# A change to a kernel

A Trainium2 kernel in raw Bass. Each change is traced through the code before it is run; then its result is given, and at the end why.

## The inputs

From the reference program:

~~~python
D_MODEL = 2048
BATCH = 1
SEQ = 256
DEPTH = 1
D_CONV = 512
N_CONV_GROUPS = 4
D_ATT = 1024
N_HEADS = 8
HEAD_DIM = 128
D_CFM = 512
N_CFM_GROUPS = 4
D_MIX = D_CONV + D_ATT + D_CFM
D_IN = 3 * D_CONV + 3 * D_ATT + 2 * D_CFM
SHORT_CONV_W = 3
CFM_CONV_W = 31
MOBA_BLOCK = 256
MOBA_TOPK = 3
Q_CHUNK = 64
N_GROUPS = 4
EXPERTS_PER_GROUP = 8
N_EXPERTS = N_GROUPS * EXPERTS_PER_GROUP
TOPK_IN_GROUP = 2
D_EXPERT = 512
ROW_BLOCK = 128
EPS = 1e-6
NEG = -1e30
kernel_name = 'hymba_parallel_conv_moba_conformer_hmoe'
_drawn_inputs = setup_inputs
def setup_inputs(seed: int = 0) -> dict:
    key = jax.random.key(seed)
    ks = jax.random.split(key, 20)
    L, D = DEPTH, D_MODEL
    def nrm(k, shape, scale):
        return jax.random.normal(k, shape, jnp.float32) * scale
    return {
        'x': nrm(ks[0], (BATCH, SEQ, D), 1.0),
        'norm1_g': 1.0 + nrm(ks[1], (L, D), 0.01),
        'w_in': nrm(ks[2], (L, D, D_IN), D ** -0.5),
        'conv_a_w': nrm(ks[3], (L, SHORT_CONV_W, D_CONV), SHORT_CONV_W ** -0.5),
        'conv_c_w': nrm(ks[4], (L, CFM_CONV_W, D_CFM), CFM_CONV_W ** -0.5),
        'conv_c_b': nrm(ks[5], (L, D_CFM), 0.01),
        'ln_c_g': 1.0 + nrm(ks[6], (L, D_CFM), 0.01),
        'ln_c_b': nrm(ks[7], (L, D_CFM), 0.01),
        'w_out': nrm(ks[8], (L, D_MIX, D), D_MIX ** -0.5),
        'norm2_g': 1.0 + nrm(ks[9], (L, D), 0.01),
        'router_g_w': nrm(ks[10], (L, D, N_GROUPS), D ** -0.5),
        'router_g_b': nrm(ks[11], (L, N_GROUPS), 0.01),
        'router_e_w': nrm(ks[12], (L, D, N_EXPERTS), D ** -0.5),
        'router_e_b': nrm(ks[13], (L, N_EXPERTS), 0.01),
        'w_gate': nrm(ks[14], (L, N_EXPERTS, D, D_EXPERT), D ** -0.5),
        'w_up': nrm(ks[15], (L, N_EXPERTS, D, D_EXPERT), D ** -0.5),
        'w_down': nrm(ks[16], (L, N_EXPERTS, D_EXPERT, D), D_EXPERT ** -0.5),
        'final_g': 1.0 + nrm(ks[17], (D,), 0.01),
    }
def setup_inputs(seed=0):
    import zlib
    import numpy as np
    out = dict(_drawn_inputs(seed))
    spreads = {}
    factors = {'norm1_g': 2.909,
     'conv_c_b': 3.441,
     'ln_c_g': 14.004,
     'ln_c_b': 49.054,
     'norm2_g': 3.218,
     'router_g_b': 8.883,
     'router_e_b': 19.693,
     'final_g': 180.779}
    for name, (base, spread) in spreads.items():
        noise = np.random.default_rng([zlib.crc32(name.encode()), seed]).standard_normal(out[name].shape)
        drawn = base * np.exp(spread * noise) if base else spread * noise
        out[name] = __import__('jax').numpy.asarray(drawn.astype(out[name].dtype))
    for name, factor in factors.items():
        out[name] = (out[name] * factor).astype(out[name].dtype)
    return out
~~~

## The kernel

This version passes the check below. Parts that the changes do not touch are left out, as marked.

~~~python
from contextlib import ExitStack
import concourse.bass as bass
from concourse import mybir
ALU = mybir.AluOpType
ACT = mybir.ActivationFunctionType
AX = mybir.AxisListType
F32 = mybir.dt.float32
F32R = mybir.dt.float32r
BF16 = mybir.dt.bfloat16
I32 = mybir.dt.int32
U32 = mybir.dt.uint32
P = 128
S = 256
T = S // P
D = 2048
C = D // P
NB = 512
J = NB // P
# ... lines 19 to 21 left out
GROUPS, PER_GROUP = 4, 8
# ... lines 23 to 29 stand in the diff
CM = C // STAGES
# ... lines 31 to 39 left out
QUARTERS = 4
BLOCKS = D // NB
# ... lines 42 to 51 left out
PIECE = C * NB // 2
# ... lines 53 to 58 left out
RETURNS = 2 * BLOCKS
# ... lines 60 to 65 left out
def hybrid_moe_program(nc, a, out):
    with ExitStack() as ctx:
        def sb(name, shape, dt=F32):
            return ctx.enter_context(nc.sbuf_tensor(name, shape, dt))
        def sem(name):
            return ctx.enter_context(nc.semaphore(name))
        x_tok = sb("x_tok", [P, T, D])
        with ExitStack() as early:
            bias_d = early.enter_context(nc.sbuf_tensor("bias_d", [P, 3 * P], F32))
# ... lines 75 to 84 stand in the diff
        with ExitStack() as early:
            h_both = early.enter_context(nc.sbuf_tensor("h_both", [P, C * 2 * S], F32R))
            stage = [early.enter_context(nc.sbuf_tensor(f"stage{m}", [P, CW], F32)) for m in range(STAGES)]
            w_hi = [early.enter_context(nc.sbuf_tensor(f"w_hi{i}", [P, CW], F32R)) for i in range(PARTS)]
            w_lo = [early.enter_context(nc.sbuf_tensor(f"w_lo{i}", [P, CW], F32R)) for i in range(PARTS)]
        ring = [sb(f"ring{k}", [P, PIECE]) for k in range(EARLY)]
# ... lines 91 to 102 left out
        def u3(at, a_, b_, pat="p (a b) -> p a b"):
# ... lines 104 to 115 left out
        sqT = u3(HC0, J, S)
        hcT, zT = u3(HC0, J, HCW), u3(Z0, J, ZC)
        xvT, bgT = u3(Q0, J, S), u3(K0, J, S)
        logits = u3(TMP0, HALF_HEADS, SOFT)
        hiddenT = sb("hiddenT", [P, J * W_ROWS])
        gates_now = sb("gates_now", [P, T, P])
# ... lines 122 to 128 stand in the diff
        y_rows = sb("y_rows", [P, HD])
# ... lines 130 to 132 left out
        before = sb("before", [P, P])
        g1 = sb("g1", [P, C])
# ... lines 135 to 141 stand in the diff
        gidx = sb("gidx", [P, T, GW], U32)
        eidx = sb("eidx", [P, T, GW], U32)
# ... lines 144 to 150 stand in the diff
        root_row = sb("root_row", [P, 24])[:, 0:1]
        pos = sb("pos", [P, T, E])
        crowd_mask = sb("crowd_mask", [P, E])
        crowd_now = sb("crowd_now", [P, T, E])
# ... lines 155 to 167 stand in the diff
        ring += [zone_u[:, k * PIECE:(k + 1) * PIECE] for k in range(RING - EARLY)]
        final_w = ring[FINAL_SLOT][:, 0:D]
        sorted_rows = sb("sorted_rows", [P, (C + 1) * SLOTS])
        x_sorted = sorted_rows[:, 0:C * SLOTS].rearrange("p (c n) -> p c n", c=C)
        x_sorted_pad = sorted_rows[:, C * SLOTS:C * SLOTS + P]
        lent_piece = sorted_rows[:, PIECE:2 * PIECE]
        yT_hi, yT_lo = (z[:, :].rearrange("p (c s) -> p c s", c=C) for z in (y_hi, y_lo))
        def x_of(z, t, c):
            return x_split[:, z, t, c // CM, c % CM, :]
# ... lines 177 to 183 left out
        bank = [ctx.enter_context(nc.psum_tensor(f"bank{i}", [P, NB], F32)) for i in range(8)]
# ... lines 185 to 212 left out
        index_ready = sem("index_ready")
        places_done = sem("places_done")
        sums_done = sem("sums_done")
        places_saved = sem("places_saved")
# ... lines 217 to 247 left out
        y_act = sem("y_act")
# ... lines 249 to 269 left out
        tables_ready = sem("tables_ready")
# ... lines 271 to 276 left out
        win_ready = sem("win_ready")
# ... lines 278 to 282 left out
        y_dve = sem("y_dve")
# ... lines 284 to 287 left out
        scattered = sem("scattered")
# ... lines 289 to 308 left out
        SS, MS, RT_, RSTD = col(0, 2), col(2, 2), col(4, 2), col(6, 2)
# ... lines 310 to 312 left out
        SLOT = small[:, 48:52]
        KOV, NONE = small[:, 52:52 + OVER], small[:, 52 + OVER:52 + 2 * OVER]
        UPPER = slice(W_ROWS, 2 * W_ROWS)
# ... lines 316 to 325 left out
        def expert_pieces(e):
            gate, up, down = (a[n][0][bass.ds(e, 1)].rearrange("e (p x) n -> p (e x n)", p=P)
# ... lines 328 to 330 left out
        HALF = (slice(0, PART), slice(PART, PIECE))
# ... lines 332 to 341 left out
        def load(sp, b, chunks, first=0):
            for m, src in list(enumerate(chunks))[first:]:
                if not (isinstance(b, int) and b == 0):
                    sp.wait_ge(lo_made, chunk(4 * b + (m - 4)))
                dst = stage[m][:, :]
                if len(src.shape) == 3:
                    dst = dst.rearrange("p (c n) -> p c n", c=CM)
                sp.dma_start(dst, src).then_inc(w_loaded[m], 16)
        def split_hi(act, b, br, m):
# ... lines 351 to 353 left out
            nc.scalar.activation(w_hi[(br + m) % PARTS][:, :], stage[m][:, :], ACT.Copy).then_inc(hi_made, 1)
        def split_lo(dve, b, br, m):
            i = (br + m) % PARTS
            dve.wait_ge(hi_made, chunk(4 * b + m))
# ... lines 358 to 370 stand in the diff
        assert not {FINAL_SLOT, LEFT_SLOT, OUT_SLOT} & set(CROWD_SLOTS)
        IN_BANK, SECOND_BANK, FIRST_BACK = 0, 7, (1, 3, 6, 0)
        block = ctx.enter_context(nc.Block())
        @block.sync
        def _(sp):
# ... lines 376 to 436 left out
            def load_half(e, k, src, h):
                slot, part = slot_of(e, k), HALF[h]
# ... lines 439 to 459 left out
            sp.wait_ge(in_used, QUARTERS + 2)
# ... lines 461 to 468 stand in the diff
                    src = expert_pieces(e)
# ... lines 470 to 487 left out
            for half in range(2):
                for k in (down_first, down_last):
                    dst, piece = ring[slot_of(E - 1, k)][:, :], src[k]
                    dst, piece = (w.rearrange("p (x n) -> p x n", x=2)[:, :, half * HD:(half + 1) * HD] for w in (dst, piece))
                    sp.dma_start(dst, piece).then_inc(last_loaded[2 * half + k - down_first], 16)
            for k in range(PIECES):
                if slot_of(E - 2, k) == FINAL_SLOT:
                    wait_used(E - 2, k)
# ... lines 496 to 501 stand in the diff
                    sp.dma_start(ring[CROWD_SLOTS[k]][:, :], src).then_inc(crowd_loaded[k], 16)
# ... lines 503 to 525 left out
        def _(pool):
            step = [0]
            def link(ins):
                step[0] += 1
                ins.then_inc(pool_step, 1)
                pool.wait_ge(pool_step, step[0])
# ... lines 532 to 534 left out
            pool.affine_select(out=ident[:, :], in_=ident[:, :], compare_op=ALU.not_equal, fill=1.0,
                               base=0, pattern=[[-1, P]], channel_multiplier=1).then_inc(consts, 1)
            pool.iota(bias_d[:, 0:P], pattern=[[1, P]], base=0, channel_multiplier=-1,
                      allow_small_or_imprecise_dtypes=True)
            link(pool.iota(bias_d[:, P:3 * P], pattern=[[1, 2 * P]], base=-P, channel_multiplier=-1,
                           allow_small_or_imprecise_dtypes=True))
            pool.affine_select(out=bias_d[:, 0:P], in_=bias_d[:, 0:P], compare_op=ALU.is_ge, fill=MASKED,
                               base=0, pattern=[[-1, P]], channel_multiplier=1).then_inc(consts, 1)
            pool.affine_select(out=bias_d[:, P:3 * P], in_=bias_d[:, P:3 * P], compare_op=ALU.is_ge, fill=MASKED,
                               base=P, pattern=[[-1, 2 * P]], channel_multiplier=1).then_inc(consts, 1)
            link(pool.memset(before[:, :], 1.0))
            pool.affine_select(out=before[:, :], in_=before[:, :], compare_op=ALU.is_ge, fill=0.0,
                               base=-1, pattern=[[1, P]], channel_multiplier=-1).then_inc(consts, 1)
            pool.tensor_copy(ones_b[:, :], ones[:, :])
            pool.wait_ge(consts, 5)
            link(pool.tensor_copy(before_b[:, :], before[:, :]))
# ... lines 551 to 561 stand in the diff
            pool.memset(rbias[:, GROUPS:GW], MASKED)
            scale = g2r[:, :, :].rearrange("p b j -> p (b j)").unsqueeze(2)
            pool.tensor_tensor(rw[:, :, 0:GROUPS], rg.rearrange("p (c g) -> p c g", c=C),
                               scale.broadcast_to([P, C, GROUPS]), ALU.mult).then_inc(rw_ready, 1)
            pool.tensor_tensor(rw[:, :, GW:], re.rearrange("p (c g) -> p c g", c=C),
                               scale.broadcast_to([P, C, E]), ALU.mult).then_inc(rw_ready, 1)
# ... lines 568 to 573 left out
        def _(act):
            step = [0]
            def link(ins):
                step[0] += 1
                ins.then_inc(act_step, 1)
                act.wait_ge(act_step, step[0])
# ... lines 580 to 731 left out
            nc.scalar.activation(xT[:, 1, 0:NB // 2], bank[5][:, 0:NB // 2], ACT.Copy).then_inc(xT_half, 1)
# ... lines 733 to 738 left out
            nc.scalar.activation(Q2, DIFF, ACT.Exp).then_inc(gates_exp, 1)
# ... lines 740 to 747 stand in the diff
                nc.scalar.activation(silu_g[:, :], bank[at][0:W_ROWS, :], ACT.Silu,
                                     scale=root_row[0:W_ROWS, :]).then_inc(silu_done, 1)
            def turned_rows(t):
                act.wait_ge(gates_turned, t + 1)
                if not (isinstance(t, int) and t == 0):
                    act.wait_ge(scattered, RETURNS * t)
                nc.scalar.activation(gatesT[:, :], bank[4][:, 0:T * P], ACT.Copy).then_inc(gatesT_ready, 1)
                act.wait_ge(down_used, J * t + J)
                nc.scalar.activation(y_rows[:, 0:NB], bank[4][:, :], ACT.Copy).then_inc(y_act, 1)
            def expert_act(t, at=IN_BANK):
                silu_rows(t, at)
                window(t + 1)
                turned_rows(t)
            def sort_out(c):
                act.wait_ge(sorted_done, c + 1)
                nc.scalar.activation(x_sorted[:, c, :], bank[SORT_BANK[c % len(SORT_BANK)]][:, :], ACT.Copy,
                                     scale=g2[:, c:c + 1]).then_inc(sorted_act, 1)
            for c in range(1, C, 2):
# ... lines 766 to 781 stand in the diff
                                     accum_out=sq_final[:, h, n:n + 1]).then_inc(done, 1)
            def last_squares(half, order):
                for h, tile in order:
                    act.wait_ge(returned, RETURNS * (E - 1) + RETURNS // 2 + 4 * half + 2 * h + tile + 1)
# ... lines 786 to 790 left out
            for z in range(2):
                js = slice(2 * z, 2 * z + 2)
                nc.scalar.activation(silu_j[:, :, js], gate_j[:, :, js], ACT.Silu,
                                     scale=root_row[0:W_ROWS, :]).then_inc(silu_done if z else silu_half, 1)
# ... lines 795 to 831 left out
        def _(dve):
            step = [0]
            def link(ins):
                step[0] += 1
                ins.then_inc(dve_step, 1)
                dve.wait_ge(dve_step, step[0])
# ... lines 838 to 934 left out
            def xv_out(m):
                if m == 1:
# ... lines 937 to 943 left out
                    for i in range(TAPS_A):
                        for j in range(J):
# ... lines 946 to 948 left out
                            else:
                                dve.wait_ge(short_tap, (i - 1) * J + j + 1)
                                ins = V.scalar_tensor_tensor(tmpT[:, j, :], zT[:, j, i:i + S], w, tmpT[:, j, :],
# ... lines 952 to 1065 left out
            def did(ins):
                route[0] += 1
                ins.then_inc(route_step, 1)
                return route[0]
            def after(n):
                dve.wait_ge(route_step, n)
            LAST = BLOCKS - 1
# ... lines 1073 to 1129 left out
            a1 = logits_of(1)
            after(a1)
            a1 = group_max(1)
            a0 = expert_index(0)
            after(a1)
            a1 = group_index(1)
            after(a1)
            a1 = other_group(1)
            mark_later(0)
            after(a1)
            a1 = mask_others(1)
            after(a1)
            a1 = expert_max(1)
            after(a1)
            a1 = expert_index(1)
# ... lines 1145 to 1151 left out
            V.tensor_tensor(DIFF, emax[:, :, 1], emax[:, :, 0], ALU.subtract).then_inc(gates_in, 1)
            after(chosen)
            for t in range(T):
                dve.wait_ge(places_done, t + 1)
                for k in range(2):
                    n[t] = did(V.scalar_tensor_tensor(mine[:, k, t, :], iota_row[:, 0:E], choice(t, k), bank[4 + t][:, 0:E],
                                                      ALU.is_equal, ALU.mult, accum_out=SLOT[:, k * T + t:k * T + t + 1]))
                after(n[t])
                n[t] = did(V.tensor_scalar(pick[:, t, :], iota_row[:, :], SLOT[:, t:t + 1], None, ALU.is_equal))
                after(n[t])
                V.scalar_tensor_tensor(pick[:, t, :], iota_row[:, :], SLOT[:, T + t:T + t + 1],
# ... lines 1163 to 1183 stand in the diff
                    V.tensor_scalar(of[:, t, 0:E], iota_row[:, 0:E], choice(t, 0), first, ALU.is_equal, ALU.mult)
                    n[t] = did(V.tensor_scalar(gate_part[:, t, :], iota_row[:, 0:E], choice(t, 1), second,
                                               ALU.is_equal, ALU.mult))
                for t in range(T):
                    after(n[t])
# ... lines 1189 to 1210 stand in the diff
                link(V.tensor_copy(over_i[:, OVER:2 * OVER], KOV[0:1, :]))
                V.engine_nop().then_inc(tables_ready, 1)
            def made_gates(t):
# ... lines 1214 to 1230 stand in the diff
                dve.wait_ge(root_made, t + 1)
                V.scalar_tensor_tensor(hidden[:, :], bank[at][UPPER, :], root_row[UPPER, :], silu_g[:, :], ALU.mult,
                                       ALU.mult).then_inc(hidden_ready, 1)
            def hidden_back(t):
                dve.wait_ge(hidden_turned, t + 1)
                V.tensor_copy(hiddenT[:, :], bank[2][:, 0:J * W_ROWS]).then_inc(hiddenT_ready, 1)
# ... lines 1237 to 1239 left out
            def upper_rows(t):
                dve.wait_ge(down_used, J * t + J)
                if not (isinstance(t, int) and t == 0):
                    dve.wait_ge(scattered, RETURNS * t)
# ... lines 1244 to 1251 stand in the diff
            a1 = did(V.tensor_tensor(SHARE2, SHARE2, GSUM, ALU.mult))
            after(a1)
            a1 = did(V.reciprocal(SHARE1, SHARE2))
            after(a1)
            a1 = did(V.tensor_tensor(SHARE1, SHARE1, RT_, ALU.mult))
            after(a1)
# ... lines 1258 to 1277 stand in the diff
                return_rows(e - 1, 0, BACK_BANK)
                hidden_rows(e)
                return_rows(e - 1, 1, BACK_BANK)
# ... lines 1281 to 1283 left out
            return_rows(0, 0, FIRST_BACK)
# ... lines 1285 to 1294 stand in the diff
                    n = 2 * half + tile
                    dve.wait_ge(scattered, RETURNS * (E - 1) + 4 * half + i + 1)
                    at = x_tok[:, h, n * NB:(n + 1) * NB]
                    V.scalar_tensor_tensor(at, bank[LAST_BANK[half][i]][:, :], gate_of[:, h, E - 1:E], at, ALU.mult,
                                           ALU.add).then_inc(returned, 1)
            def scale_left(t):
                dve.wait_ge(returned, RETURNS // 2 + RETURNS * (E - 1) + 2 * t + 2)
                V.tensor_tensor(left_scaled[:, t, :], x_tok[:, t, LEFT], final_w[:, LEFT], ALU.mult)
            def final_mean(t):
                dve.wait_ge(fin_squared, 2 * t + 6)
                link(V.tensor_reduce(SS[:, t:t + 1], sq_final[:, t, :], AX.X, ALU.add))
                V.tensor_scalar(MS[:, t:t + 1], SS[:, t:t + 1], 1.0 / D, EPS, ALU.mult, ALU.add).then_inc(fin_ms, 1)
# ... lines 1307 to 1313 left out
            e = E - 1
# ... lines 1315 to 1321 stand in the diff
            for z in range(2):
                js = slice(2 * z, 2 * z + 2)
# ... lines 1324 to 1329 left out
            dve.wait_ge(turned_half, 1)
# ... lines 1331 to 1337 stand in the diff
            scale_left(1)
# ... lines 1339 to 1342 left out
            for lo in (HD, HD + NB):
                scaled_out(0, slice(lo, lo + NB)).then_inc(fin_ready, 1)
# ... lines 1345 to 1352 left out
            with dve.If(flag > 0):
                mask, now, kept = crowd_mask[:, :], crowd_now[:, :, :], crowd_kept[:, :]
                for i in range(OVER):
                    crowd_link(V.tensor_scalar(mask, ramp[:, :], KOV[:, i:i + 1], None, ALU.is_equal))
# ... lines 1357 to 1363 stand in the diff
                    crowd_link(V.tensor_reduce(root_of[:, :, E + i], now, AX.X, ALU.add))
                with dve.Fori(E, E + OVER) as t:
# ... lines 1366 to 1371 left out
                dve.wait_ge(crowd_squared, RETURNS)
                crowd_link(V.tensor_reduce(SS, sq_final[:, :, :], AX.X, ALU.add))
                V.tensor_scalar(MS, SS, 1.0 / D, EPS, ALU.mult, ALU.add).then_inc(crowd_ms, 1)
# ... lines 1375 to 1380 left out
        def _(pe):
            M = nc.tensor
# ... lines 1383 to 1579 left out
            score_tile(BLOCKS - 1, 1)
# ... lines 1581 to 1606 stand in the diff
                for t in range(T):
# ... lines 1608 to 1612 left out
            def sort(c):
                if c == GROUP:
                    pe.wait_ge(places_saved, T + 1)
# ... lines 1616 to 1621 left out
            def gate_up(t, q, gate, up, rows_of, into=IN_BANK, part=range(C // QUARTERS)):
# ... lines 1623 to 1630 stand in the diff
                pe.wait_ge(gates_made, T * t + T)
                if not (isinstance(t, int) and t == 0):
                    pe.wait_ge(y_act, t)
# ... lines 1634 to 1645 left out
            def down(t, first, last, arrived):
                pe.wait_ge(gatesT_ready, t + 1)
                pe.wait_ge(hiddenT_ready, t + 1)
                if not (isinstance(t, int) and t == 0):
                    pe.wait_ge(y_dve, t)
                for j in range(J):
                    arrived(j)
                    for n in range(2):
                        for upper in range(2):
                            at = (j % 2) * PART + (2 * upper + n) * NB
                            ins = M.matmul(bank[4 + n][upper * W_ROWS:(upper + 1) * W_ROWS, :],
# ... lines 1657 to 1673 stand in the diff
                slot, count = piece_at(e, k)
# ... lines 1675 to 1686 left out
            def first_expert(q):
# ... lines 1688 to 1692 left out
                    arrived_at(0, 1)
# ... lines 1694 to 1700 stand in the diff
            first_expert(0)
# ... lines 1702 to 1709 left out
            pe.wait_ge(win_ready, 1)
# ... lines 1711 to 1729 left out
            def expert(t, of, waits, arrived):
# ... lines 1731 to 1743 left out
                scatter(t - 1, 1, BACK_BANK)
                turn_hidden(t)
# ... lines 1746 to 1765 stand in the diff
            last_quarter(e, 1)
# ... lines 1767 to 1791 left out
# ... lines 1792 to 1798 stand in the diff
            pe.wait_ge(win_ready, e)
            last_quarter(e, 0)
            back(e - 1, 0)
# ... lines 1802 to 1810 stand in the diff
            pe.wait_ge(hiddenT_half, 1)
# ... lines 1812 to 1854 left out
~~~

## The check

Each version is built for the chip and then run in the instruction-level simulator with its race detector on. The run must end, and the outputs must be finite and agree with the reference within bounds. A version can fail by a data race, a semaphore race, a deadlock, NaN or inf, wrong values, a read of memory that it has not written, or a refusal by the build. The simulator fills memory that was never written with NaN and refuses most reads of bytes that still belong to an earlier tile. The race detector takes semaphore waits and drains, with what follows from them, as order. Queue order serves between TensorE's matmuls and transposes, except in the row-tile case below; on another engine it does not order a compute instruction's write after an earlier compute instruction's read, whatever the distance. It also counts as data races, when nothing orders them, two engines on one PSUM bank and 32-partition quadrant, reads included; two matmuls from different row tiles of one tiling mode into one bank and quadrant; and two Pool instructions in which different Q7 cores both read or both write the same 16 partitions, the cores being counted from each operand's start partition. A wait on an engine's compute instruction covers its earlier compute instructions. Most reads of SBUF or PSUM bytes last written under another tensor's name are refused, padding included.

## Change 1, to the kernel above

~~~diff
--- before.py
+++ after.py
@@ -23,7 +23,9 @@
 E = GROUPS * PER_GROUP
 SLOTS = 2 * S
 W_ROWS = 64
-OVER = SLOTS // W_ROWS - 1
+W_TILE = W_ROWS // T
+OVER = T * (2 * P // (W_TILE + 1))
+APART = 1024
 HD = D // 2
 EPS = 1e-6
 STAGES = 4
@@ -75,10 +77,9 @@
             rstdT = early.enter_context(nc.sbuf_tensor("rstdT", [P, S], F32))
             parT = early.enter_context(nc.sbuf_tensor("parT", [P, J, N_PAR], F32))
             rw = early.enter_context(nc.sbuf_tensor("rw", [P, C, RW], F32))
-        pick = sb("pick", [P, T, SLOTS], F32R)
-        starts = sb("starts", [P, E + OVER + 1])
-        counts = sb("counts", [P, E + OVER])
-        over = sb("over", [P, 4, E])
+        pick = sb("pick", [P, T, S], F32R)
+        starts = sb("starts", [P, T, E + OVER + 1])
+        over = sb("over", [P, 8, E])
         gate_part = sb("gate_part", [P, T, E])
         mine = sb("mine", [P, 2, T, E])
         root_of = sb("root_of", [P, T, E + OVER])
@@ -122,7 +123,7 @@
         gatesT = sb("gatesT", [P, T * P])
         rows_now = sb("rows_now", [P, NB])
         silu_g, hidden = rows_now[W_ROWS:, :], rows_now[0:W_ROWS, :]
-        sq_out = (pick[:, 0, :], rows_now[:, :])
+        sq_out = (pick[:, :, :].rearrange("p t n -> p (t n)"), rows_now[:, :])
         win_t = sb("win", [P, C * W_ROWS])
         win = win_t[:, :].rearrange("p (c n) -> p c n", c=C)
         xT = win_t[:, :].rearrange("p (t n) -> p t n", t=T)
@@ -135,7 +136,7 @@
         g2 = sb("g2", [P, C])
         g2r = sb("g2r", [P, BLOCKS, J])
         rbias = sb("rbias", [P, RW])
-        small = sb("small", [P, 72])
+        small = sb("small", [P, 52 + 2 * OVER])
         lg = sb("lg", [P, T, RW])
         gmax = sb("gmax", [P, T, GW])
         emax = sb("emax", [P, T, GW])
@@ -144,7 +145,7 @@
         gexp = sb("gexp", [P, T, GW])
         sq_parts = sb("sq_parts", [P, T, BLOCKS])
         index = sb("index", [P, T, 2, E + 1], BF16)
-        s33 = sb("s33", [P, E + 1])
+        s33 = sb("s33", [P, T, E + 1])
         rank = sb("rank", [P, T, E + OVER])
         gate_of = sb("gate_of", [P, T, E + OVER])
         masked = sb("masked", [P, T, E])
@@ -155,13 +156,13 @@
         crowd_kept = sb("crowd_kept", [P, T])
         sq_final = sb("sq_final", [P, T, D // NB])
         ramp = sb("ramp", [P, E])
-        iota_row = sb("iota_row", [P, SLOTS])
+        iota_row = sb("iota_row", [P, S])
         grp_of = sb("grp_of", [P, E])
         ones_b = sb("ones_b", [P, P], BF16)
         before_b = sb("before_b", [P, P], BF16)
         from_b = sb("from_b", [P, P], BF16)
-        iota_win = sb("iota_win", [P, 2 * W_ROWS])
-        start_i = sb("start_i", [1, E + OVER + 1], I32)
+        iota_win = sb("iota_win", [P, T, 2 * W_ROWS])
+        start_i = sb("start_i", [1, T, E + OVER + 1], I32)
         over_i = sb("over_i", [1, 2 * OVER], I32)
         with ExitStack() as mixers:
             y_hi, y_lo = (mixers.enter_context(nc.sbuf_tensor(n, [P, C * S], F32R)) for n in ("y_hi", "y_lo"))
@@ -358,13 +359,15 @@
             nc.vector.tensor_tensor(w_lo[i][:, :], stage[m][:, :], w_hi[i][:, :].bitcast(F32),
                                     ALU.subtract).then_inc(lo_made, 1)
         def x_sorted_from(first):
-            return sorted_rows[:, bass.ds(first, C * SLOTS)].rearrange("p (c n) -> p c n", c=C)[:, :, 0:W_ROWS]
+            return sorted_rows[:, bass.ds(first, C * SLOTS)].rearrange("p (c n) -> p c n", c=C)[:, :, 0:W_TILE]
         SCORE_BANK, TURN_BANK, OUT_BANK = (6, 7, 0, 1), (2, 3, 6, 7), (4, 5, 0, 1)
         SORT_BANK, GROUP = (1, 3, 6, 2, 7, 5), 4
         MEAN_BANK, VAR_BANK, MIXED_BANK = 6, 2, (2, 0)
-        BACK_BANK, BACK_ORDER = (1, 3, 6, 7), (0, 2, 1, 3)
+        BACK_BANK, BACK_ORDER = (1, 3, 6, 7), tuple((h, upper) for upper in range(2) for h in range(T))
         LAST_BANK = (BACK_BANK, (0, 2, 4, 5))
         LAST_ORDER = tuple((h, tile) for h in range(T) for tile in range(2))
+        def rows_of_tile(h, upper):
+            return slice(upper * W_ROWS + h * W_TILE, upper * W_ROWS + (h + 1) * W_TILE)
         SQUARES_SLOT, LEFT_SLOT, OUT_SLOT = 0, 3, 4
         left_scaled, final_out = (ring[k][:, 0:T * n].rearrange("p (t n) -> p t n", t=T)
                                   for k, n in ((LEFT_SLOT, HD), (OUT_SLOT, D)))
@@ -461,8 +464,6 @@
             load_half(2, up_first, third, 1)
             load_half(2, gate_last, third, 1)
             load_next(2, down_last, slot_of(2, down_last), third)
-            sp.wait_ge(tables_ready, 1)
-            flag = sp.value_load(over_i[0:1, OVER:OVER + 1], min_val=0, max_val=E)
             with sp.Fori(1, ROUNDS) as i:
                 for r in range(ROUND):
                     e = i * ROUND + r
@@ -496,6 +497,8 @@
             assert FINAL_SLOT not in [slot_of(E - 1, k) for k in range(PIECES)]
             assert FINAL_SLOT in [slot_of(E - 2, k) for k in range(PIECES)] and FINAL_SLOT not in CROWD_SLOTS
             sp.dma_start(final_w, a["final_g"].rearrange("(o d) -> o d", o=1).broadcast_to([P, D])).then_inc(fg_loaded, 16)
+            sp.wait_ge(tables_ready, 1)
+            flag = sp.value_load(over_i[0:1, OVER:OVER + 1], min_val=0, max_val=E)
             def load_crowd(t, e):
                 sp.wait_ge(down_used, J * t)
                 for k, src in enumerate(expert_pieces(e)):
@@ -551,11 +554,12 @@
             pool.tensor_tensor(from_b[:, :], ones_b[:, :], before_b[:, :], ALU.subtract).then_inc(consts, 1)
             pool.iota(ramp[:, :], pattern=[[-1, E]], base=E, channel_multiplier=0,
                       allow_small_or_imprecise_dtypes=True).then_inc(consts, 1)
-            pool.iota(iota_win[:, :], pattern=[[0, 2], [1, W_ROWS]], base=0, channel_multiplier=0,
-                      allow_small_or_imprecise_dtypes=True)
+            for t in range(T):
+                pool.iota(iota_win[:, t, :], pattern=[[0, 2], [APART, T], [1, W_TILE]], base=-APART * t, channel_multiplier=0,
+                          allow_small_or_imprecise_dtypes=True)
             pool.iota(grp_of[:, :], pattern=[[1, GROUPS], [0, PER_GROUP]], base=0, channel_multiplier=0,
                       allow_small_or_imprecise_dtypes=True).then_inc(consts, 1)
-            pool.iota(iota_row[:, :], pattern=[[1, SLOTS]], base=0, channel_multiplier=0,
+            pool.iota(iota_row[:, :], pattern=[[1, S]], base=0, channel_multiplier=0,
                       allow_small_or_imprecise_dtypes=True).then_inc(consts, 1)
             link(pool.memset(rw[:, :, GROUPS:GW], 0.0))
             pool.wait_ge(router_loaded, ROUTER_LOADS)
@@ -740,8 +744,10 @@
             act.wait_ge(router_loaded, ROUTER_LOADS)
             nc.scalar.activation(warm[:, :], warm[:, :], ACT.Silu)
             def window(t):
-                first = act.value_load(start_i[0:1, bass.ds(t, 1)], min_val=0, max_val=SLOTS)
-                nc.scalar.activation(win, x_sorted_from(first), ACT.Copy).then_inc(win_ready, 1)
+                for h in range(T):
+                    first = act.value_load(start_i[0:1, h, bass.ds(t, 1)], min_val=h * S, max_val=(h + 1) * S)
+                    ins = nc.scalar.activation(win[:, :, h * W_TILE:(h + 1) * W_TILE], x_sorted_from(first), ACT.Copy)
+                ins.then_inc(win_ready, 1)
             def silu_rows(t, at=IN_BANK):
                 act.wait_ge(root_made, t + 1)
                 act.wait_ge(in_used, QUARTERS * t + QUARTERS)
@@ -766,16 +772,16 @@
                 sort_out(c)
             act.wait_ge(sorted_act, C // 2)
             act.wait_ge(sorted_dve, C // 2)
-            act.wait_ge(starts_ready, 1)
+            act.wait_ge(starts_ready, T)
             window(1)
             silu_rows(0)
             turned_rows(0)
             expert_act(1, SECOND_BANK)
             expert_act(2)
+            with act.Fori(3, E - 1) as e:
+                expert_act(e)
             act.wait_ge(tables_ready, 1)
             flag = act.value_load(over_i[0:1, OVER:OVER + 1], min_val=0, max_val=E)
-            with act.Fori(3, E - 1) as e:
-                expert_act(e)
             def final_square(half, h, tile, done):
                 n = 2 * half + tile
                 nc.scalar.activation(ring[SQUARES_SLOT][:, (BLOCKS * h + n) * NB:(BLOCKS * h + n + 1) * NB], x_tok[:, h, n * NB:(n + 1) * NB], ACT.Square,
@@ -1163,21 +1169,27 @@
                                        pick[:, t, :].bitcast(F32), ALU.is_equal, ALU.add).then_inc(pick_ready, 1)
             rows_lo(BLOCKS - 1, 1)
             dve.wait_ge(sums_done, 1)
-            V.tensor_copy(s33[:, :], bank[7][:, 0:E + 1]).then_inc(places_saved, 1)
+            V.tensor_copy(s33[:, :, :], bank[7][:, 0:T * W_ROWS].rearrange("p (t e) -> p t e", t=T)[:, :, 0:E + 1]).then_inc(places_saved, 1)
             for t in range(T):
                 V.tensor_copy(pos[:, t, :], bank[4 + t][:, 0:E]).then_inc(places_saved, 1)
             def sort_out(c):
                 dve.wait_ge(sorted_done, c + 1)
                 V.tensor_scalar(x_sorted[:, c, :], bank[SORT_BANK[c % len(SORT_BANK)]][:, :], g2[:, c:c + 1],
                                 None, ALU.mult).then_inc(sorted_dve, 1)
+            left, start, now = (over[:, T * i:T * i + T, :] for i in range(3))
+            mask, most = over[:, 3 * T, :], over[:, 3 * T + 1, :]
+            every = mask.unsqueeze(1).broadcast_to([P, T, E])
             dve.wait_ge(places_saved, T + 1)
-            V.memset(starts[:, E:], 0.0)
+            sort_out(0)
+            sort_out(2)
             V.memset(x_sorted_pad, 0.0)
-            a1 = did(V.tensor_copy(starts[:, 0:E], s33[:, 0:E]))
-            V.tensor_tensor(counts[:, 0:E], s33[:, 1:E + 1], s33[:, 0:E], ALU.subtract)
-            after(a1)
-            V.tensor_copy(start_i[:, 0:E], starts[0:1, 0:E]).then_inc(starts_ready, 1)
-            sort_out(0)
+            sort_out(4)
+            sort_out(6)
+            V.memset(starts[:, :, E:], 0.0)
+            for t in range(T):
+                V.tensor_scalar(start_i[:, t, 0:E], s33[0:1, t, 0:E], float(S * t), None, ALU.add).then_inc(starts_ready, 1)
+            V.tensor_copy(start[:, :, :], s33[:, :, 0:E])
+            V.tensor_tensor(left[:, :, :], s33[:, :, 1:E + 1], s33[:, :, 0:E], ALU.subtract)
             def by_choice(of, values):
                 for t in range(T):
                     first, second = values(t)
@@ -1189,22 +1201,20 @@
                     n[t] = did(V.tensor_tensor(of[:, t, 0:E], of[:, t, 0:E], gate_part[:, t, :], ALU.add))
                 after(n[T - 1])
             for t in range(T):
-                V.tensor_tensor(rank[:, t, 0:E], pos[:, t, :], s33[:, 0:E], ALU.subtract)
+                V.tensor_tensor(rank[:, t, 0:E], pos[:, t, :], s33[:, t, 0:E], ALU.subtract)
             by_choice(root_of, lambda t: (RSTD[:, t:t + 1], RSTD[:, t:t + 1]))
-            sort_out(2)
-            left, start, mask, now = (over[:, i, :] for i in range(4))
             def crowded(i):
-                link(V.scalar_tensor_tensor(mask, left, float(W_ROWS), ramp[:, :], ALU.is_gt, ALU.mult))
+                link(V.tensor_tensor(most, left[:, 0, :], left[:, 1, :], ALU.max))
+                link(V.scalar_tensor_tensor(mask, most, float(W_TILE), ramp[:, :], ALU.is_gt, ALU.mult))
                 link(V.tensor_reduce(KOV[:, i:i + 1], mask, AX.X, ALU.max))
                 link(V.tensor_scalar(mask, ramp[:, :], KOV[:, i:i + 1], None, ALU.is_equal))
-                V.scalar_tensor_tensor(start, mask, float(W_ROWS), start, ALU.mult, ALU.add)
-                link(V.scalar_tensor_tensor(left, mask, -float(W_ROWS), left, ALU.mult, ALU.add))
-                V.tensor_tensor(gate_part[:, 0, :], mask, start, ALU.mult)
-                link(V.tensor_tensor(now, mask, left, ALU.mult))
-                V.tensor_reduce(starts[:, E + i:E + i + 1], gate_part[:, 0, :], AX.X, ALU.add)
-                link(V.tensor_reduce(counts[:, E + i:E + i + 1], now, AX.X, ALU.add))
+                V.scalar_tensor_tensor(left, every, -float(W_TILE), left, ALU.mult, ALU.add)
+                link(V.scalar_tensor_tensor(start, every, float(W_TILE), start, ALU.mult, ALU.add))
+                link(V.tensor_tensor(now, every, start, ALU.mult))
+                link(V.tensor_reduce(starts[:, :, E + i], now, AX.X, ALU.add))
             def crowded_tables():
-                V.tensor_copy(start_i[:, E:], starts[0:1, E:])
+                for t in range(T):
+                    V.tensor_scalar(start_i[:, t, E:], starts[0:1, t, E:], float(S), float(S * t), ALU.min, ALU.add)
                 link(V.tensor_scalar(NONE, KOV, -1.0, float(E), ALU.mult, ALU.add))
                 link(V.tensor_scalar(NONE, NONE, float(E - 1), None, ALU.min))
                 link(V.tensor_copy(over_i[:, 0:OVER], NONE[0:1, :]))
@@ -1214,17 +1224,17 @@
                 if not (isinstance(t, int) and t == 0):
                     dve.wait_ge(gates_turned, t)
                 for h in range(T):
-                    V.tensor_scalar(gates_now[:, h, :], iota_win[:, :], rank[:, h, bass.ds(t, 1)], root_of[:, h, bass.ds(t, 1)],
+                    V.tensor_scalar(gates_now[:, h, :], iota_win[:, h, :], rank[:, h, bass.ds(t, 1)], root_of[:, h, bass.ds(t, 1)],
                                     ALU.is_equal, ALU.mult).then_inc(gates_made, 1)
             def made_roots(t):
                 dve.wait_ge(gates_turned, t + 1)
                 V.tensor_reduce(root_row[:, :], bank[4][:, 0:T * P], AX.X, ALU.add).then_inc(root_made, 1)
-            def return_rows(t, h, banks, part=range(4)):
-                for i in part:
-                    n = BACK_ORDER[i]
-                    dve.wait_ge(scattered, RETURNS * t + (4 * h + i + 1))
+            def return_rows(t, p, banks):
+                for i, (h, upper) in enumerate(BACK_ORDER):
+                    n = p + 2 * upper
+                    dve.wait_ge(scattered, RETURNS * t + (4 * p + i + 1))
                     at = x_tok[:, h, n * NB:(n + 1) * NB]
-                    V.scalar_tensor_tensor(at, bank[banks[n]][:, :], gate_of[:, h, bass.ds(t, 1)], at, ALU.mult,
+                    V.scalar_tensor_tensor(at, bank[banks[i]][:, :], gate_of[:, h, bass.ds(t, 1)], at, ALU.mult,
                                            ALU.add).then_inc(returned, 1)
             def hidden_made(t, at=IN_BANK):
                 dve.wait_ge(silu_done, t + 1)
@@ -1244,8 +1254,6 @@
                 V.tensor_copy(y_rows[:, NB:HD], bank[5][:, :]).then_inc(y_dve, 1)
             dve.sem_inc(returned, RETURNS // 2)
             made_gates(0)
-            sort_out(4)
-            sort_out(6)
             dve.wait_ge(gates_exp, T + 1)
             a1 = did(V.tensor_scalar(SHARE2, Q2, 1.0, None, ALU.add))
             after(a1)
@@ -1258,20 +1266,17 @@
             a1 = did(V.tensor_tensor(SHARE2, SHARE1, Q2, ALU.mult))
             after(a1)
             by_choice(gate_of, lambda t: (SHARE1[:, t:t + 1], SHARE2[:, t:t + 1]))
-            V.tensor_copy(left, counts[:, 0:E])
-            link(V.tensor_copy(start, starts[:, 0:E]))
-            for i in range(2):
-                crowded(i)
             made_roots(0)
             for c in range(8, C, 2):
                 sort_out(c)
-            for i in range(2, 5):
+            for i in range(3):
                 crowded(i)
             hidden_rows(0)
-            for i in range(5, OVER):
+            for i in range(3, 5):
                 crowded(i)
             upper_rows(0)
-            crowded_tables()
+            for i in range(5, 8):
+                crowded(i)
             def expert_dve(e):
                 made_gates(e)
                 made_roots(e)
@@ -1285,10 +1290,15 @@
             hidden_rows(1, SECOND_BANK)
             return_rows(0, 1, FIRST_BACK)
             upper_rows(1)
+            for i in range(8, 11):
+                crowded(i)
             expert_dve(2)
-            flag = dve.value_load(over_i[0:1, OVER:OVER + 1], min_val=0, max_val=E)
+            for i in range(11, OVER):
+                crowded(i)
+            crowded_tables()
             with dve.Fori(3, E - 1) as e:
                 expert_dve(e)
+            flag = dve.value_load(over_i[0:1, OVER:OVER + 1], min_val=0, max_val=E)
             def last_returns(half, part=range(4)):
                 for i in part:
                     h, tile = LAST_ORDER[i]
@@ -1315,7 +1325,7 @@
             made_gates(e)
             return_rows(e - 1, 0, BACK_BANK)
             made_roots(e)
-            return_rows(e - 1, 1, BACK_BANK, range(0, 2))
+            return_rows(e - 1, 1, BACK_BANK)
             dve.wait_ge(root_made, e + 1)
             hidden_j, up_j, silu_j = (r.rearrange("p (k j) -> p k j", j=J)
                                       for r in (hidden[:, :], bank[IN_BANK][UPPER, :], silu_g[:, :]))
@@ -1331,7 +1341,6 @@
             V.tensor_copy(hiddenT[:, 0:2 * W_ROWS], bank[2][:, 0:2 * W_ROWS]).then_inc(hiddenT_half, 1)
             dve.wait_ge(hidden_turned, e + 1)
             V.tensor_copy(hiddenT[:, 2 * W_ROWS:], bank[5][:, 0:2 * W_ROWS]).then_inc(hiddenT_ready, 1)
-            return_rows(e - 1, 1, BACK_BANK, range(2, 4))
             last_returns(0)
             dve.wait_ge(fg_loaded, 16)
             scale_left(0)
@@ -1357,7 +1366,7 @@
                     every = mask.unsqueeze(1).broadcast_to([P, T, E])
                     crowd_link(V.tensor_tensor(now, pos[:, :, :], every, ALU.mult))
                     crowd_link(V.tensor_reduce(kept, now, AX.X, ALU.add))
-                    V.tensor_scalar(rank[:, :, E + i], kept, starts[:, E + i:E + i + 1], None, ALU.subtract)
+                    V.tensor_tensor(rank[:, :, E + i], kept, starts[:, :, E + i], ALU.subtract)
                     crowd_link(V.tensor_tensor(now, gate_of[:, :, 0:E], every, ALU.mult))
                     crowd_link(V.tensor_reduce(gate_of[:, :, E + i], now, AX.X, ALU.add))
                     crowd_link(V.tensor_tensor(now, root_of[:, :, 0:E], every, ALU.mult))
@@ -1581,26 +1590,24 @@
             pe.wait_ge(consts, ROUTE_CONSTS)
             for i in range(KEEP_ROUTE):
                 M.matmul(bank[0][:, 0:P], ones_b[:, :], before_b[:, :], start=True, stop=True)
-            pe.wait_ge(index_ready, T)
             for t in range(T):
+                pe.wait_ge(index_ready, t + 1)
                 dst = bank[4 + t][:, 0:E]
                 for k in range(2):
                     M.matmul(dst, before_b[:, :], index[:, t, k, 1:], start=(k == 0), stop=False)
-                    M.matmul(dst, from_b[:, :], index[:, t, k, 0:E], start=False, stop=False)
-                    other = index[:, 1, k, 0:E] if t == 0 else index[:, 0, k, 1:]
-                    ins = M.matmul(dst, ones_b[:, :], other, start=False, stop=(k == 1))
+                    ins = M.matmul(dst, from_b[:, :], index[:, t, k, 0:E], start=False, stop=(k == 1))
                 ins.then_inc(places_done, 1)
             for t in range(T):
                 for k in range(2):
-                    ins = M.matmul(bank[7][:, 0:E + 1], ones_b[:, :], index[:, t, k, :], start=(t == 0 and k == 0),
-                                   stop=(t == T - 1 and k == 1))
+                    ins = M.matmul(bank[7][:, t * W_ROWS:t * W_ROWS + E + 1], ones_b[:, :], index[:, t, k, :], start=(k == 0),
+                                   stop=(k == 1))
             ins.then_inc(sums_done, 1)
             for i in range(KEEP_PICK):
                 M.matmul(bank[0][:, 0:P], ones_b[:, :], before_b[:, :], start=True, stop=True)
             def sort_part(c, t, z):
                 last = t == T - 1 and z == 1
-                ins = M.matmul(bank[SORT_BANK[c % len(SORT_BANK)]][:, :], x_of(z, t, c), pick[:, t, :],
-                               start=(t == 0 and z == 0), stop=last)
+                ins = M.matmul(bank[SORT_BANK[c % len(SORT_BANK)]][:, t * S:(t + 1) * S], x_of(z, t, c), pick[:, t, :],
+                               start=(z == 0), stop=(z == 1))
                 if last:
                     ins.then_inc(sorted_done, 1)
             def first_group():
@@ -1623,8 +1630,8 @@
                 half, dst = (q % 2) * PART, bank[into]
                 for i in part:
                     c, at = q * (C // QUARTERS) + i, slice(half + i * NB, half + (i + 1) * NB)
-                    M.matmul(dst[0:W_ROWS, :], rows_of[:, c, 0:W_ROWS], gate[:, at], start=(c == 0), stop=(c == C - 1))
-                    ins = M.matmul(dst[UPPER, :], rows_of[:, c, 0:W_ROWS], up[:, at], start=(c == 0), stop=(c == C - 1))
+                    M.matmul(dst[0:W_ROWS, :], rows_of[:, c], gate[:, at], start=(c == 0), stop=(c == C - 1))
+                    ins = M.matmul(dst[UPPER, :], rows_of[:, c], up[:, at], start=(c == 0), stop=(c == C - 1))
                 if part[-1] == C // QUARTERS - 1:
                     ins.then_inc(in_used, 1)
             def turn_gates(t):
@@ -1657,17 +1664,15 @@
                                            hiddenT[:, j * W_ROWS:(j + 1) * W_ROWS], (last if j >= 2 else first)[:, at:at + NB],
                                            start=(j == 0), stop=(j == J - 1))
                     ins.then_inc(down_used, 1)
-            def scatter(t, h, banks, part=range(4)):
+            def scatter(t, p, banks):
                 pe.wait_ge(gatesT_ready, t + 1)
-                pe.wait_ge(y_act, t + 1)
-                pe.wait_ge(y_dve, t + 1)
-                for n in (BACK_ORDER[i] for i in part):
-                    rows_at = UPPER if n >= 2 else slice(0, W_ROWS)
-                    at = (n % 2) * NB
-                    M.matmul(bank[banks[n]][:, :], gatesT[rows_at, h * P:(h + 1) * P], y_rows[rows_at, at:at + NB],
+                pe.wait_ge(y_dve if p else y_act, t + 1)
+                for at_bank, (h, upper) in zip(banks, BACK_ORDER):
+                    rows_at = rows_of_tile(h, upper)
+                    M.matmul(bank[at_bank][:, :], gatesT[rows_at, h * P:(h + 1) * P], y_rows[rows_at, p * NB:(p + 1) * NB],
                              start=True, stop=True).then_inc(scattered, 1)
-            def banks_free(t, h):
-                pe.wait_ge(returned, RETURNS * t + (4 * h + RETURNS // 2))
+            def banks_free(t, p):
+                pe.wait_ge(returned, RETURNS * t + (4 * p + RETURNS // 2))
             def piece(e, k):
                 return ring[slot_of(e, k)]
             def arrived_at(e, k, more=0):
@@ -1694,7 +1699,8 @@
                 if q == 2:
                     arrived_at(0, 2)
                     arrived_at(0, 3)
-                gate_up(0, q, lent_piece if q < 2 else piece(0, 2), piece(0, q // 2 * 2 + 1), x_sorted)
+                gate_up(0, q, lent_piece if q < 2 else piece(0, 2), piece(0, q // 2 * 2 + 1),
+                        x_sorted.rearrange("p c (t n) -> p c t n", t=T)[:, :, :, 0:W_TILE])
             first_group()
             for c in range(GROUP, HC):
                 sort(c)
@@ -1746,20 +1752,20 @@
                 down(t, piece(of, 4), piece(of, 5), arrived)
             for e in range(2, ROUND):
                 expert(e, e, arrived_in(e), arrived_down(e))
-            pe.wait_ge(tables_ready, 1)
-            flag = pe.value_load(over_i[0:1, OVER:OVER + 1], min_val=0, max_val=E)
             assert ROUND * PIECES % RING == 0 and len(TURN) == RING
             per_round = 16 * ROUND * PIECES // RING
             with pe.Fori(1, ROUNDS) as i:
                 for r in range(ROUND):
                     of, more = ROUND + r, i * per_round - per_round
                     expert(i * ROUND + r, of, arrived_in(of, more), arrived_down(of, more))
+            pe.wait_ge(tables_ready, 1)
+            flag = pe.value_load(over_i[0:1, OVER:OVER + 1], min_val=0, max_val=E)
             def last_quarter(e, q):
                 pe.wait_ge(last_in[e - (E - 2)][q], 2 * 16)
                 gate_up(e, q, piece(e, q // 2 * 2), piece(e, q // 2 * 2 + 1), win)
-            def back(e, h, part=range(4)):
-                banks_free(e, h)
-                scatter(e, h, BACK_BANK, part)
+            def back(e, p):
+                banks_free(e, p)
+                scatter(e, p, BACK_BANK)
             e = E - 2
             pe.wait_ge(win_ready, e)
             last_quarter(e, 0)
@@ -1792,7 +1798,7 @@
             def last_scatter(half):
                 pe.wait_ge(y_dve if half else y_act, E)
                 for i, (h, tile) in enumerate(LAST_ORDER):
-                    rows_at = UPPER if tile else slice(0, W_ROWS)
+                    rows_at = rows_of_tile(h, tile)
                     M.matmul(bank[LAST_BANK[half][i]][:, :], gatesT[rows_at, h * P:(h + 1) * P],
                              y_rows[rows_at, half * NB:(half + 1) * NB], start=True, stop=True).then_inc(scattered, 1)
             e = E - 1
@@ -1802,9 +1808,8 @@
             last_quarter(e, 1)
             turn_gates(e)
             last_quarter(e, 2)
-            back(e - 1, 1, range(0, 2))
+            back(e - 1, 1)
             last_quarter(e, 3)
-            back(e - 1, 1, range(2, 4))
             last_turn(0)
             last_turn(1)
             pe.wait_ge(gatesT_ready, E)
~~~

### Trace

1. The diff, in order.
 - Constants: `W_TILE` = 64/2 = 32, `OVER` = 2·(256//33) = 14, `APART` = 1024.
 - Tables: `pick` is [P,2,256]; `starts`, `s33`, `iota_win` and `start_i` gain a T axis; `counts` goes; `over` has 8 rows; `small` has 80 columns.
 - Helpers: 32-column windows, a new `BACK_ORDER`, `rows_of_tile`.
 - SP, PE, ACT and DVE read `flag` later.
 - Pool: new iotas. ACT: two copies per window, and `starts_ready` at T.
 - DVE: sort copies earlier, per-tile crowd search, `return_rows` by column half.
 - PE: places, sums and sort per tile; 32-row scatters; one wait dropped per scatter; the last experts' split scatter merged.

2. Places. Bank 4+t gets `before_b` × `index[...,1:]` plus `from_b` × `index[...,0:E]`. With columns cumulative over experts, as the removed cross-tile term implies, this is the position inside the tile, 0..255, so a 256-wide `iota_row` and `pick` suffice. The wait is `index_ready` at t+1. The line that increments it is left out; the old wait at T and `mark_later(0)` fit one increment per tile. Tile 1's logits are read by `logits_of(1)` before `expert_index(0)`, so the earlier start overtakes no visible bank reader.

3. Sums. Bank 7 columns 0..32 and 64..96 each start at k=0. Tile 1's start clears bits over the whole bank. Does that spoil tile 0? Its group is complete, and the Trainium skill's PSUM page says that bits are cleared, not data. `s33` reads only the written columns, after `sums_done`.

4. Sort. A bank has columns 0..255 for tile 0 and 256..511 for tile 1, each started at z=0. An order of z outside t would lose tile 0's partial sum. The printed `for t in range(T):` opens `first_group` with t outside. The body of `sort(c)` is left out, so its order is not shown; nothing printed points to the bad one.

5. DVE now does `sort_out(0)`, (2), (4), (6) before the starts. Can this block? PE's c=4 waits for `places_saved` at 3, already incremented; c=6 reuses bank 1, freed by `sort_out(0)`; c=7 reuses bank 3, freed by ACT's c=1. PE needs `gates_made` only later. No cycle. The wait `sorted_done` at 7 is reachable before `first_expert(0)`.

6. Windows. `start_i[:, t]` = `s33` + 256t lies in [0,256] and [256,512], matching min_val and max_val. With first=512 the slice ends at 8704 = 17·512. The furthest element read is 512+7680+31 = 8223, inside the pad 8192..8319 that DVE zeroes before `starts_ready`. ACT waits at T=2, one increment per tile, plus both `sorted_` counts. Rows past an expert's own are finite and get zero roots. `win_ready` still rises once per window, on the second copy, which covers the first.

7. Expert 0 reads `x_sorted` as [P,c,2,32], so the stationary operand has two free dimensions, 2×32 = 64 columns for `dst[0:W_ROWS]`. Dimension 0 still steps partitions, so the operand is legal in form. `win[:, c]` is plain 64 columns.

8. Gates. `iota_win` for tile 0 has blocks 0..31 and 1024..1055, for tile 1 -1024..-993 and 0..31, each repeated twice. Ranks stay within ±512, so a token matches only in its tile's rows: h=0 in 0..31 and 64..95, h=1 in 32..63 and 96..127. That is exactly `rows_of_tile`. `root_row` then sums one token per row.

9. Crowd search. `over` rows are `left` 0-1, `start` 2-3, `now` 4-5, `mask` 6, `most` 7. `left` and `start` are written before `by_choice`, whose `after` waits cover them. In `crowded`, the `left` update is unlinked, but the linked `start` update behind it covers it before the next read. `starts[:, :, E+i]` is written from the linked `now`. Is 14 enough? A tile of 256 rows gives at most 7 extras, at 33 rows each; two tiles give 14. Unused entries give KOV 0, no mask, start 0. Starts past 256 are clamped only in the index, and their ranks are all negative. `small` ends at 52+28 = 80 exactly. The calls run 0-2, 3-4, 5-7, 8-10, 11-13: all 14 before `crowded_tables()`.

10. Late `flag`. SP, PE and ACT each wait `tables_ready` before their load; DVE's copies to `over_i` are linked. In the ACT loop `window(e+1)` reaches at most index 31 of each `start_i` row, and DVE's `crowded_tables()` writes indices 32 on: disjoint bytes. The table index is 32 or more only after the wait.

11. Scatter. For p=0 it reads `y_rows[:, 0:NB]`, written by ACT, and waits `y_act`; for p=1 it reads `NB:HD`, written by DVE, and waits `y_dve`. What else did the dropped `y_dve` wait protect? Bank 5: `down` waits `y_dve` at t, and the final turn into bank 5 follows `back(e - 1, 1)`, which waits it. Bank 4 is guarded by `y_act` in `turn_gates`. The result block is p+2·upper, matching `down`'s weight offset (2·upper+n)·NB with n=p.

12. Row tiles. Four 32-row matmuls start at 0, 32, 64 and 96, which the Trainium skill's TensorE page allows, and write four different banks. On reuse, (h,upper) keeps its bank and `banks_free` waits 8t+4p+4: 4 at t=0, p=0 from the initial increment, 8 at p=1, 12 at t=1. `LAST_ORDER` swaps row tiles in banks 3 and 6. Are those ordered? `last_scatter(0)` waits `y_act` at E, which follows `down`, then `hiddenT`, which DVE makes after all of `return_rows(e - 1, 1)`. Those reads waited for the earlier matmuls. Closed.

13. Merged tail. PE issues all four of `back(e - 1, 1)` before quarter 3; `banks_free` needs the p=0 returns, which DVE does before `made_roots(e)`. DVE's p=1 returns need only those four. `gatesT` is rewritten after `scattered` at 8e, which is 4+4 per expert. No cycle.

14. Space. `pick` loses 2048 bytes and `iota_row` 1024; additions total below 2 KiB. The total shrinks.

15. No fault follows from the printed lines. The riskiest new access is the 32-row scatter with swapped row tiles in the last expert, closed by the `hiddenT` chain behind `return_rows(e - 1, 1, BACK_BANK)`. What remains open is the unseen order in `sort(c)` and the builder's view of the three-dimensional stationary operand. The forecast is a pass.

Verdict before the run: it passes the check (chance of passing: 77 in 100).

### Result

The version was refused by the build.

~~~text
AssertionError: matmul: the stationary operand (lhsT) lowers to [[8704, 128], [256, 2], [1, 32]], which must be a [K, M] pattern with exactly one free dimension (got 3 dims including the partition dim); slice or rearrange lhsT so its free dims merge (the compiler back end: "RHS AP can only have one free dimension")
  line 1389, in hybrid_moe_program: @block.tensor
  line 1707, in _: first_expert(0)
  line 1702, in first_expert: gate_up(0, q, lent_piece if q < 2 else piece(0, 2), piece(0, q // 2 * 2 + 1),
  line 1633, in gate_up: M.matmul(dst[0:W_ROWS, :], rows_of[:, c], gate[:, at], start=(c == 0), stop=(c == C - 1))
~~~

## Trying a fix

The message refuses a stationary operand of pattern [[8704, 128], [256, 2], [1, 32]]: 8704 is the row length of `sorted_rows`, 256 the distance between the tiles' halves of a sorted column block, 32 is `W_TILE`. The change's new argument of `first_expert` keeps tile and row as separate dimensions, and `rows_of[:, c]` hands both to the matmul. Because 256 is not 32, they cannot merge. Step 7 took this as legal because partitions stay in dimension 0, but one free dimension is required. A repair must put each tile's 32 rows in their own output rows. Copying both into `win` would need new ordering, since quarters 0 and 1 run while `lent_piece` covers the later columns. Splitting each matmul by tile inside `gate_up` needs none; `win` stays one 64-column operand.

~~~diff
--- before.py
+++ after.py
@@ -1631,6 +1631,11 @@
                 for i in part:
                     c, at = q * (C // QUARTERS) + i, slice(half + i * NB, half + (i + 1) * NB)
-                    M.matmul(dst[0:W_ROWS, :], rows_of[:, c], gate[:, at], start=(c == 0), stop=(c == C - 1))
-                    ins = M.matmul(dst[UPPER, :], rows_of[:, c], up[:, at], start=(c == 0), stop=(c == C - 1))
+                    whole = len(rows_of.shape) == 3
+                    width = W_ROWS if whole else W_TILE
+                    lots = [rows_of[:, c]] if whole else [rows_of[:, c, h] for h in range(T)]
+                    for base, w in ((0, gate), (W_ROWS, up)):
+                        for h, lot in enumerate(lots):
+                            row = base + h * width
+                            ins = M.matmul(dst[row:row + width, :], lot, w[:, at], start=(c == 0), stop=(c == C - 1))
                 if part[-1] == C // QUARTERS - 1:
                     ins.then_inc(in_used, 1)
~~~

Each expert 0 matmul now has one free dimension of 32, writing rows at 0, 32, 64 or 96 of bank 0. The start flags clear one quadrant each, so the four groups do not disturb one another, and all use the full 128 partitions as one row tile. `in_used` still rises once, on the last matmul. Remaining risks are the builder's view of a 32-row tile at 96, which the scatter also needs, and a later fault hidden by this refusal. Chance of passing: 75 in 100.

The patched version failed with a data race.

~~~text
RaceCondition: Single-core race (core 0)
WRITE(h_both) without proper synchronization with prior op WRITE(rw) which is Pool instruction #24, but this WRITE is only synchronized with Pool instructions through #18.
Prior Instruction I-536 :  PL Memset out=[dt.float32@rw_set+4:[[640, 128], [40, 16], [1, 4]]] mode=Const constant=0  update:S[pool_step]++1
Current Instruction I-568 : ACT Activation wait:S[turned]>=1 out=[dt.float32r@h_both_set:[[8192, 128], [1, 256]]] in=[dt.float32@bank4_set:[[512, 128], [1, 256]], 0, dt.float32@g1_set:[[16, 128], [1, 1]], 0] func=ActivationFunctionType.Copy  update:S[turned_act]++1
~~~

### A second try, on top of the first

The first fault is gone: the build accepted the split matmuls, and a second fault that it hid now shows. Pool's memset of `rw` (instruction #24) is not ordered before ACT's write of `h_both`, which is synchronized only through #18, so the two tensors share bytes. `rw` ends the first `early` block, whose bytes are reused by `pick` through `root_of`; `h_both` follows those. Before the change these took 4096+160+156+512+256+512+312 = 6004 bytes a partition, afterwards 2048+376+1024+256+512+368 = 4584. The shrunken `pick` chiefly set it off. Step 14 counted only the total. A repair must start `h_both` no earlier than before. Moving `s33`, `rank`, `gate_of`, `pos` and `crowd_now` in front of it adds 1512 bytes there and none overall; their printed writes follow the routing matmuls.

~~~diff
--- before.py
+++ after.py
@@ -84,4 +84,9 @@
         mine = sb("mine", [P, 2, T, E])
         root_of = sb("root_of", [P, T, E + OVER])
+        s33 = sb("s33", [P, T, E + 1])
+        rank = sb("rank", [P, T, E + OVER])
+        gate_of = sb("gate_of", [P, T, E + OVER])
+        pos = sb("pos", [P, T, E])
+        crowd_now = sb("crowd_now", [P, T, E])
         with ExitStack() as early:
             h_both = early.enter_context(nc.sbuf_tensor("h_both", [P, C * 2 * S], F32R))
@@ -146,12 +151,7 @@
         sq_parts = sb("sq_parts", [P, T, BLOCKS])
         index = sb("index", [P, T, 2, E + 1], BF16)
-        s33 = sb("s33", [P, T, E + 1])
-        rank = sb("rank", [P, T, E + OVER])
-        gate_of = sb("gate_of", [P, T, E + OVER])
         masked = sb("masked", [P, T, E])
         root_row = sb("root_row", [P, 24])[:, 0:1]
-        pos = sb("pos", [P, T, E])
         crowd_mask = sb("crowd_mask", [P, E])
-        crowd_now = sb("crowd_now", [P, T, E])
         crowd_kept = sb("crowd_kept", [P, T])
         sq_final = sb("sq_final", [P, T, D // NB])
~~~

With 4584+1512 = 6096 bytes in front of it, `h_both` starts past its old place, so it clears `rw` again. `ring` and the tensors up to `index` shift by the same amount, and the total stays what the change made it. `s33` and `pos` are written after `sums_done`, behind the matmuls that likely read `rw`. An early write of a moved table on a left-out line, or a third fault further on, would still fail the run. Chance of passing: 77 in 100.

The patched version passed the check.

The run confirms the cure under the check; no chip ran the patched version. The split matmuls cure the operand, and the moved tables separate `h_both` from `rw` without an added wait. The layout was inferred from printed sizes, and the routing matmuls' reads of `rw` from left-out lines. The second try's "A repair must start `h_both` no earlier than before" was too strict: a start past the end of `rw` would also remove this race. Given up is expert 0's pair of 64-column matmuls per chunk, now four of 32. No other printed place needs mending.

## Why change 1 failed

The build's message gives the first rule: a stationary operand is `[K, M]` with one free dimension, whatever its total of columns. `rows_of[:, c, 0:W_ROWS]` kept it before the change, as one run of 64 columns in a chunk. The second rule is that two accesses of shared bytes under different tensors' names must be ordered where one of them is a write; between Pool and ACT that takes a wait. Before the change `h_both` began far enough on that it needed no order after Pool's writes of `rw`; smaller tables in front took that distance away.

On a chip. The build refuses this version, so no program exists and nothing reaches a chip.

The trace in hindsight. Step 7 went wrong. It wrote out the failing shape, "two free dimensions, 2×32 = 64 columns", and closed with "legal in form" because "Dimension 0 still steps partitions". That settles only the partition rule; the number of free dimensions was assumed. Step 15 listed "the builder's view of the three-dimensional stationary operand" as open, yet still forecast a pass. The change's own `win[:, c]` keeps one dimension for every later window, so only expert 0 stood out.

Step 14 ended with "The total shrinks" and took that as harmless. The first two `early` blocks reuse addresses, so a smaller table in front of the second block moves everything behind it. The step never compared the new start of `h_both` with the end of `rw`. The printed sizes of `bias_d`, `rstdT` and `rw` alone come to 1536+1024+2560 = 5120 bytes a partition, past the new start at 4584, so step 15's "No fault follows from the printed lines" was false.

Step 8's "within ±512" holds: positions lie in 0..256, and the crowd starts, which step 9 lets pass 256, do so by at most 7·32 = 224. Step 9's "at 33 rows each" fits only an expert's first extra, since a later one takes 32 rows; the bound of 7 per tile still stands. Step 12's "keeps its bank" leaves out `FIRST_BACK`, whose fourth block goes to bank 0 in place of 7. Steps 4 and 12 named no fault, and the patched version leaves `sort_part` and `scatter` as the change made them.

To carry over. When a change makes a matmul's stationary operand out of two separated column ranges, write its lowered `[step, count]` list and check that the free dimensions merge into one. The total column count and a legal partition step do not show this. When a change resizes tables between two scoped allocations, compare the addresses of what follows with what was freed, and not only the total.
